# A change to a kernel

A Trainium2 kernel in raw Bass. Each change is traced through the code before it is run; then its result is given, and at the end why.

## The inputs

From the reference program:

~~~python
D_MODEL = 1024
BATCH = 1
SEQ = 256
DEPTH = 2
N_A_LAYERS = DEPTH // 2
N_B_LAYERS = DEPTH - N_A_LAYERS
CONV_WIDTH = 31
DIFF_HEADS = 8
DIFF_HEAD_DIM = 64
DIFF_V_DIM = 2 * DIFF_HEAD_DIM
ROT_DIM = DIFF_HEAD_DIM // 4
ROPE_THETA = 500000.0
Q_BLOCK = 128
MEM_TOKENS = 256
MEM_HEADS = 4
MEM_HEAD_DIM = D_MODEL // MEM_HEADS
FFN_HIDDEN = -(-(8 * D_MODEL) // (3 * 256)) * 256
RMS_EPS = 1e-6
LN_EPS = 1e-5
SUBLN_EPS = 1e-5
DEPTH_2 = 1
HEAD_DIM = 64
N_HEADS = D_MODEL // HEAD_DIM
NSA_HEADS = N_HEADS // 2
SWA_HEADS = N_HEADS - NSA_HEADS
NSA_KV = 2
NSA_GROUP = NSA_HEADS // NSA_KV
SWA_KV = 2
SWA_GROUP = SWA_HEADS // SWA_KV
MIX_WIDTH = (NSA_HEADS + SWA_HEADS) * HEAD_DIM
SWA_WINDOW = 128
NSA_WINDOW = 512
CMP_LEN = 32
CMP_STRIDE = 16
CMP_HIDDEN = 256
SLC_BLOCK = 64
SLC_TOPK = 16
NSA_BRANCHES = 3
BAND_QBLOCK = 128
SLC_QCHUNK = 64
D_FF = 2816
CONV_WIDTH_2 = 3
ROPE_THETA_2 = 10000.0
NEG = -1e30
BIG = 1e9
IN_WIDTH = int(sum(IN_SIZES))
def setup_inputs(seed=0):
    out = dict(first_inputs(seed))
    for name, value in second_inputs(seed + 1).items():
        if name != "x":
            out[name + "_2"] = value
    return out
def setup_inputs(seed=0):
    import zlib
    import numpy as np
    out = dict(_drawn_inputs(seed))
    spreads = {}
    factors = {'norm_mix': 3.047,
     'norm_mem': 8.0,
     'conv_b_pw1': 4.466,
     'conv_ln_b': 3.877,
     'kv_norm': 3.374,
     'diff_lambda_q1': 3.781,
     'diff_lambda_k1': 5.542,
     'diff_lambda_q2': 2.847,
     'diff_lambda_k2': 5.1,
     'diff_subln_g': 3.686,
     'swa_sinks_2': 4.062,
     'conv_b_2': 3.345}
    for name, (base, spread) in spreads.items():
        noise = np.random.default_rng([zlib.crc32(name.encode()), seed]).standard_normal(out[name].shape)
        drawn = base * np.exp(spread * noise) if base else spread * noise
        out[name] = __import__('jax').numpy.asarray(drawn.astype(out[name].dtype))
    for name, factor in factors.items():
        out[name] = (out[name] * factor).astype(out[name].dtype)
    return out
~~~

## The kernel

This version passes the check below. Parts that the changes do not touch are left out, as marked.

~~~python
import concourse.bass as bass
from concourse import mybir
from contextlib import ExitStack, contextmanager
import math
import numpy as np
F32 = mybir.dt.float32
F32R = mybir.dt.float32r
BF16 = mybir.dt.bfloat16
I32 = mybir.dt.int32
U32 = mybir.dt.uint32
ALU = mybir.AluOpType
ACT = mybir.ActivationFunctionType
AX_X = mybir.AxisListType.X
P = 128
D = 1024
S = 256
# ... lines 17 to 29 left out
CMP_LEN, CMP_STRIDE = 32, 16
NCMP = S // CMP_STRIDE - 1
# ... lines 32 to 41 left out
PLAN = [
    ("pw1", 8, 8), ("memk", 4, 4), ("memv", 8, 8), ("pw2", 4, 4),
    ("memq0", 4, 4), ("attn_mem0", 0, 4), ("memo0", 4, 4), ("gu0", 22, 22), ("down0", 12, 4),
    ("diffk", 4, 4), ("diffq", 4, 4), ("diffv", 4, 4), ("memk1", 4, 0), ("attn_diff", 0, 8), ("diffo", 4, 4),
    ("memq1", 4, 4), ("attn_mem1", 0, 4), ("memo1", 4, 4), ("gu1", 22, 22), ("down1", 12, 4),
    ("win", 8, 8), ("winv", 2, 2), ("cmp", 4, 2), ("attn_nsa", 0, 8), ("wout", 4, 4),
# ... lines 48 to 57 left out
NTILES = {n: t for n, t, _ in PLAN}
# ... lines 59 to 123 left out
def build(nc, weights, consts, x_in, mem_in, positions, out):
    ctx = ExitStack()
    with ctx:
        def sb(name, shape, dt=F32, where=ctx):
            return where.enter_context(nc.sbuf_tensor(name, shape, dt))
        def sem(name):
            return ctx.enter_context(nc.semaphore(name))
# ... lines 131 to 152 left out
        ones = sb("ones", [P, P])
# ... lines 154 to 185 left out
        acc = [ctx.enter_context(nc.psum_tensor(f"acc{j}", [P, 2, S], F32)) for j in range(2)]
        sc = ctx.enter_context(nc.psum_tensor("sc", [P, 4, 2 * S], F32))
        tp = ctx.enter_context(nc.psum_tensor("tp", [P, 2 * S], F32))
        st = ctx.enter_context(nc.psum_tensor("st", [P, 2 * S], F32))
        tap_sums = sc[:, 0, 0:S], sc[:, 1, 0:S]
        first_acc = tp[:, :].rearrange("p (a b) -> p a b", a=2)
        second_tp = acc[1][:, :, :].rearrange("p a b -> p (a b)")
# ... lines 193 to 198 left out
        tile_done, acc_free = sem("tile_done"), sem("acc_free")
# ... lines 200 to 204 left out
        t_done, pt_ready, pv_done = sem("t_done"), sem("pt_ready"), sem("pv_done")
# ... lines 206 to 218 left out
        sq = Steps(s_sq, [("mix0", 4), ("ln", 4), ("pw2", 4), ("memo0", 4), ("down0", 4), ("attn_diff", 8), ("diffo", 4),
                          ("memo1", 4), ("down1", 4), ("attn_nsa", 8), ("wout", 4), ("post", 4), ("down2", 4)])
# ... lines 221 to 297 left out
        ATTN = {"attn_mem0": mem_units(0), "attn_diff": diff_units(), "attn_mem1": mem_units(1),
                "attn_nsa": nsa_units()}
        CMP_UNIT = 8
        U0, n_units = {}, 0
        for name, _, _ in PLAN:
# ... lines 303 to 305 left out
        CMP_UNIT += U0["attn_nsa"]
# ... lines 307 to 314 left out
        def _(sp):
# ... lines 316 to 362 left out
        def _(pool):
# ... lines 364 to 374 left out
            with pc.loop(DC + 2, 4, 2) as i:
                for b in range(2):
                    pool.wait_ge(prod_ready, 2 * i + (b - 3))
                    n = CONV_ACT[b] // 2
                    while n > 1:
# ... lines 380 to 396 left out
        def _(pe):
# ... lines 398 to 404 left out
            def late_keys(k, part):
# ... lines 406 to 411 left out
                for c in range(4 * (part % 2), 4 * (part % 2) + 4):
                    mm = pe.matmul(acc[1][:, m, :], raw[k % 2][:, c, m * P:(m + 1) * P], MEM[:, c, :],
# ... lines 414 to 416 left out
            def whole(j, name, i, per, k, turned=False, src=None):
# ... lines 418 to 424 left out
                for m in range(2):
                    o = slice(m * P, (m + 1) * P)
                    for c in range(KC):
                        w, x = src[:, c, :], MEM[:, c, :]
                        mm = pe.matmul(acc[j][:, m, :], x[:, o] if turned else w[:, o], w if turned else x,
                                       start=c == 0, stop=c == KC - 1)
                mm.then_inc(tile_done, 1)
            def columns(j, xhi, xlo, m, ks=range(KC), turned=False, first=True, last=True, to=None):
                o = slice(m * P, (m + 1) * P)
                for k in ks:
                    w, wl, x, xl = whi[j][:, k, :], wlo[j][:, k, :], xhi[:, k, :], xlo[:, k, :]
                    a, z = first and k == ks[0], last and k == ks[-1]
                    dst = (acc[j] if to is None else to)[:, m, :]
# ... lines 438 to 490 left out
            def down(name, source):
                def group(i, g, follow=False):
                    pe.wait_ge(acc_free, 2 * i + (G0[name] + g + 1))
                    for part in range(3):
                        j = (3 * g + part) % 2
                        ks = range(8 * part, min(8 * part + 8, FC))
                        tile_in(6 * i + (L0[name] + 3 * g + part))
                        for some in (ks[:4], ks[4:]):
                            if follow:
                                pe.wait_ge(s_h, h.at(source, some[-1] // 2 + 1))
                            for m in range(2):
                                for k in some:
                                    o = slice(m * P, (m + 1) * P)
                                    mm = three(acc[g][:, m, :], whi[j][:, k - 8 * part, o], wlo[j][:, k - 8 * part, o],
                                               FH[:, k, :], FL[:, k, :], m == k == 0, m == 1 and k == FC - 1)
                        mm.then_inc(tile_done, 1)
                group(0, 0, follow=True)
                group(0, 1)
                for g in range(2):
                    group(1, g)
            def norm_stats(name, src=SQ, ready=None, chunks=DC):
                if N0[name] > 0:
                    pe.wait_ge(st_used, N0[name])
                for k in range(chunks):
                    if ready:
                        ready(k)
                    mm = pe.matmul(st[:, 0:S], ones[:, :], src[:, k, :], start=k == 0, stop=k == chunks - 1)
                mm.then_inc(stat_ready, 1)
            def norm(name, before):
                norm_stats(name, SQ, lambda k: pe.wait_ge(s_sq, sq.at(before, k // 2 + 1)) if k % 2 == 0 else None)
            def to_tokens(name):
                pe.wait_ge(st_used, N0[name] + 1)
                pe.wait_ge(acc_free, G0[{"attn1": "diffk", "pre2": "win"}[name]] + 3)
                for tt in range(NT):
                    mm = pe.matmul(st[:, tt:tt + 1], R[0:1, tt * P:(tt + 1) * P], ones[0:1, 0:1], start=True, stop=True)
                mm.then_inc(tokens_ready, 1)
            def group_stats(name, g):
                norm_name, columns_of = {"attn_diff": ("sub", lambda slot: slot), "attn_nsa": ("out2", lambda slot: slot // 4)}[name]
                slot = [u["slot"] for u in ATTN[name] if u["group"] == g][0] - (Q_SLOT if name == "attn_nsa" else 0)
                pe.wait_ge(s_sq, sq.at(name, g + 1))
                if g == 0:
                    pe.wait_ge(st_used, N0[norm_name])
                for tt in range(NT):
                    col = 2 * columns_of(slot) + tt
                    mm = pe.matmul(st[:, col:col + 1], SQ[:, slot, tt * P:(tt + 1) * P], ones[:, 0:1],
                                   start=g == tt == 0, stop=g == 7 and tt == NT - 1)
                if g == 7:
                    mm.then_inc(stat_ready, 1)
            def spread(name, jobs):
                pe.wait_ge(rt_ready, RT[name] + 1)
                for col, dst in jobs:
                    mm = pe.matmul(dst, rt[:, RT[name], col:col + 1].broadcast_to((P, P)), ident, start=True, stop=True)
                mm.then_inc(spread_ready, 1)
            def cmp_scores(n):
                banks = [sc[:, 2 * (n % 2) + m, 0:P].rearrange("p (c t k) -> p c t k", c=4, t=2) for m in range(2)]
                for c in range(4):
                    for qt in range(NT):
                        for m in range(2):
                            r = slice(64 * m, 64 * m + 64)
                            pe.matmul(banks[m][:, c, qt, 0:NCMP], A[r, Q_SLOT + c, qt * P:(qt + 1) * P], KCm[r, 0:NCMP],
                                      start=c == qt == 0, stop=False)
                for qt in range(NT):
                    for m in range(2):
                        mask = cmask_b[:, 16 * qt:16 * qt + NCMP].unsqueeze(1).broadcast_to((P, 4, NCMP))
                        mm = pe.matmul(banks[m][:, :, qt, 0:NCMP], ident_b[:, :], mask, start=False, stop=qt == NT - 1)
                return mm
            def nsa_scores(u, n):
                nk, qt, c = u["keys"], u["qt"], u["c"]
                dst = [two_branches(sc[:, 2 * (n % 2) + m, :], nk) for m in range(2)]
                for m in range(2):
                    r = slice(64 * m, 64 * m + 64)
                    pe.matmul(dst[m], A[r, Q_SLOT + c, qt * P:(qt + 1) * P], A[r, KS_SLOT:KS_SLOT + 2, 0:nk], start=True, stop=False)
                for m in range(2):
                    mm = pe.matmul(dst[m][:, :, nk - P:nk], ident_b[:, :], causal_b[:, :].unsqueeze(1).broadcast_to((P, 2, P)),
                                   start=False, stop=True)
                return mm
            def nsa_values(u):
                qt, c = u["qt"], u["c"]
                for b in range(2):
                    for kt in range(qt + 1):
                        for m in range(2):
                            r = slice(64 * m, 64 * m + 64)
                            pe.matmul(acc[0][r, 0, qt * P:(qt + 1) * P], V2[:, kt, b * P + 64 * m:][:, 0:64],
                                      PT[:, b, m * S + kt * P:][:, 0:P], start=b == kt == 0, stop=False)
                for m in range(2):
                    r = slice(64 * m, 64 * m + 64)
# ... lines 577 to 582 stand in the diff
                ends = {u["group"]: k for k, u in enumerate(units)}
                for s in range(len(units) + 3):
                    if s in steps:
                        steps[s]()
                    if s < len(units):
                        u, n = units[s], u0 + s
                        if n >= 2:
                            pe.wait_ge(exp_done, n - 1)
                        if u["kind"] == "cmp":
                            mm = cmp_scores(n)
                        elif u["kind"] == "nsa":
                            mm = nsa_scores(u, n)
                        for m, (products, masks) in enumerate(u.get("S", ())):
                            dst = sc[:, 2 * (n % 2) + m, :]
                            for k, (q, key) in enumerate(products):
                                mm = pe.matmul(dst[:, 0:u["keys"]], q, key, start=k == 0,
                                               stop=k == len(products) - 1 and not masks)
                        for m, (products, masks) in enumerate(u.get("S", ())):
                            dst = sc[:, 2 * (n % 2) + m, :]
                            for k, (mask, c0, w) in enumerate(masks):
                                mm = pe.matmul(dst[:, c0:c0 + w], ident_b[:, :], mask if w < P else mask[:, :],
                                               start=False, stop=k == len(masks) - 1)
# ... lines 605 to 610 stand in the diff
                        if u["kind"] == "cmp":
                            for qt in range(NT):
                                for m in range(2):
                                    mm = pe.transpose(tp[:, (2 * qt + m) * P:(2 * qt + m + 1) * P],
                                                      PC[:, qt, m, :, :].rearrange("p c k -> p (c k)"), ident)
                        elif u["kind"] == "nsa":
                            for b, bank in enumerate((tp[:, :], second_tp)):
                                for kt in range(u["qt"] + 1):
                                    for m in range(2):
                                        mm = pe.transpose(bank[:, m * S + kt * P:][:, 0:P],
                                                          EW[:, n % 2, m, b * u["keys"] + kt * P:][:, 0:P], ident)
                        for m, c0, w, to in u.get("T", ()):
                            mm = pe.transpose(tp[0:w, to:to + P], E[:, n % 3, m, c0:c0 + w], ident)
                        mm.then_inc(t_done, 1)
# ... lines 625 to 630 stand in the diff
                            mm = nsa_values(u)
                        for (rows, c0, w), v, (kn, p0, pw), first, last in u.get("PV", ()):
                            dst = acc[g % 2 if "mem" in name else 0][:, :, :].rearrange("p a b -> p (a b)")
                            mm = pe.matmul(dst[rows, c0:c0 + w], v, PT[0:kn, n % 2, p0:p0 + pw], start=first, stop=last)
                        mm.then_inc(pv_done, 1)
                    if s in between:
                        late_keys(*between[s])
                    if summed < 8 and s >= ends[summed] + 7 and (name == "attn_diff" or s > 10):
                        group_stats(name, summed)
                        summed += 1
                while summed < 8:
                    group_stats(name, summed)
                    summed += 1
            stage("pw1", Hhi, Hlo, source="x0", norm_name="mix0")
            pe.wait_ge(mem_loaded, 16)
            with loop(pe, 2) as i:
                for j in range(2):
                    whole(j, "memk", i, 2, j)
            def value_tile(k):
                whole(k % 2, "memv", 0, 8, k, turned=True, src=held[k % 2] if k >= 6 else None)
            def mean_of(chunks):
                for k in chunks:
                    pe.wait_ge(conv_done, 1 + k + 1)
                    mm = pe.matmul(st[:, 0:S], ones[:, :], UC[:, k, :], start=k == 0, stop=k == DC - 1)
                return mm
            for k in (0, 1, 2):
                value_tile(k)
            pe.wait_ge(st_used, N0["ln_mu"])
            mean_of(range(5))
            value_tile(3)
            mean_of((5, 6))
            value_tile(4)
            mean_of((7,)).then_inc(stat_ready, 1)
            value_tile(5)
            pe.wait_ge(squares_summed, SUMMED.index("ln_var") + 1)
            norm_stats("ln_var", chunks=2)
            for k in (6, 7):
                value_tile(k)
            stage("pw2", Ohi, Olo, source="ln")
            pe.wait_ge(consts_ready, 1)
            for layer, before in ((0, "pw2"), (1, "diffo")):
                stage(f"memq{layer}", Hhi, Hlo, source=before, norm_name=f"mem{layer}")
                pe.wait_ge(acc_free, G0[f"attn_mem{layer}"] + 2)
                attention(f"attn_mem{layer}")
                stage(f"memo{layer}", Ohi, Olo, source=f"attn_mem{layer}")
                stage(f"gu{layer}", Hhi, Hlo, source=f"memo{layer}", norm_name=f"ffn{layer}")
                down(f"down{layer}", f"gu{layer}")
                if layer == 1:
                    break
                stage("diffk", Hhi, Hlo, source="down0", norm_name="attn1")
                stage("diffq", H2hi, H2lo)
                to_tokens("attn1")
                stage("diffv", Hhi, Hlo, turned=True)
                pe.wait_ge(acc_free, G0["attn_diff"] + 2)
                pe.wait_ge(rot_used, ROT0["win"])
                attention("attn_diff", between={0: (0, 0), 1: (0, 1), 2: (0, 2), 3: (0, 3), 5: (1, 0), 7: (1, 1), 9: (1, 2), 11: (1, 3),
                                                13: (2, 0), 15: (2, 1), 17: (2, 2), 18: (2, 3)})
                for part in range(4):
                    late_keys(3, part)
                pe.wait_ge(late_free, 4)
                spread("sub", [(2 * hd + tt, sc[:, hd // 2, (hd % 2) * S + tt * P:][:, 0:P])
                               for hd in range(DIFF_HEADS) for tt in range(NT)])
                stage("diffo", Ohi, Olo, source="sub")
            stage("win", Hhi, Hlo, source="down1", norm_name="pre2")
            to_tokens("pre2")
            stage("winv", Hhi, Hlo, turned=True)
            for kv in range(2):
                pe.wait_ge(s_h, h.at("z", kv + 1))
                pe.wait_ge(acc_free, G0["cmp"] + kv + 1)
                for part in range(2):
                    tile_in(L0["cmp"] + 2 * kv + part)
                    for k in range(KC):
                        z = [FHf[:, (2 * kv + l) * 480 + (8 * part + k) * ROWS:][:, 0:ROWS] for l in range(2)]
                        mm = three(acc[kv][0:ROWS, 0, :], z[0], z[1], whi[part][:, k, :], wlo[part][:, k, :],
                                   part == k == 0, part == 1 and k == KC - 1)
                    mm.then_inc(tile_done, 1)
            def turn_hidden():
                pe.wait_ge(hid_ready, 2)
                pe.wait_ge(st_used, N0["pre2"] + 1)
                for kv in range(2):
                    for m in range(2):
                        mm = pe.transpose(st[:, (2 * kv + m) * 64:][:, 0:ROWS], SG[0:ROWS, kv, m * P:(m + 1) * P],
                                          C("ident")[0:ROWS, 0:ROWS])
                mm.then_inc(hid_turned, 1)
            def compressed():
                pe.wait_ge(hid_copied, 1)
                for hd in range(2):
                    for m in range(2):
                        pe.matmul(st[64 * hd:64 * hd + 64, S:S + NCMP], C("cmp_w2", 64 * m, 64),
                                  HCm[:, 0, m, hd, 0:NCMP], start=m == 0, stop=m == 1)
                for hd in range(2):
                    for m in range(2):
                        for c in range(4):
                            mm = pe.matmul(st[32 * c:32 * c + 32, S + P + 64 * hd:][:, 0:64], HCm[:, 1, m, hd, :],
# ... lines 725 to 727 left out
            pe.wait_ge(acc_free, G0["attn_nsa"] + 2)
            attention("attn_nsa", {3: turn_hidden, 5: compressed, 8: lambda: pe.wait_ge(cmp_ready, 1)})
# ... lines 730 to 736 left out
        def _(act):
# ... lines 738 to 794 left out
            def as_it_is(name, k):
                at = ROT_SLOT[name] + 2 * k
                act.wait_ge(tile_done, T0[name] + k + 1)
                src = first_acc if k == 0 and name != "diffq" else acc[k % 2][:, :, :]
# ... lines 799 to 808 left out
            def late_keys(k):
                act.wait_ge(tile_done, T0["memk1"] + k + 1)
                act.activation(pair(MKV, DC + 2 * k), acc[1][:, :, :], ACT.Copy).then_inc(late_free, 1)
# ... lines 812 to 842 left out
            def attention(name, steps={}):
                units, u0 = ATTN[name], U0[name]
                def copy_probabilities(u, n):
# ... lines 846 to 858 left out
                    if u["kind"] in ("mem", "diff") or u["keys"] == S:
                        w = max(to for *_, to in u["T"]) + P
# ... lines 861 to 864 left out
                for s in range(len(units) + 5):
# ... lines 866 to 894 left out
                    if s >= 5 and units[s - 5]["last"]:
# ... lines 896 to 899 left out
                        else:
                            slot = units[s - 5]["slot"]
                            to = slot - (Q_SLOT if name == "attn_nsa" else 0)
# ... lines 903 to 957 left out
            def key_tile(k):
                act.wait_ge(tile_done, T0["memk"] + k + 1)
                act.activation(pair(MKV, 2 * k), acc[k % 2][:, :, :], ACT.Copy).then_inc(acc_free, 1)
            def value_tile(k):
                act.wait_ge(tile_done, T0["memv"] + k + 1)
                act.activation(pair(MKV, 2 * DC + 2 * k), acc[k % 2][:, :, :], ACT.Copy).then_inc(acc_free, 1)
# ... lines 964 to 1001 left out
            for layer in range(2):
# ... lines 1003 to 1012 left out
                attention("attn_diff", {5: lambda: late_keys(0), 12: lambda: late_keys(1)})
# ... lines 1014 to 1041 left out
            attention("attn_nsa")
# ... lines 1043 to 1048 left out
        def _(dve):
# ... lines 1050 to 1082 left out
            def inverse_root(name, n, div, eps, dst, times=None, between=None):
                dve.wait_ge(stat_ready, N0[name] + 1)
                v, y, a = (nw[:, q, 0:n] for q in range(3))
                if times is None:
                    dve.tensor_scalar(v, st[:, 0:n], 1.0 / div, eps, op0=ALU.mult, op1=ALU.add).then_inc(st_used, 1)
                    dve.wait_ge(st_used, N0[name] + 1)
                else:
                    dve.scalar_tensor_tensor(out=v, in0=st[:, 0:n], scalar=1.0 / div, in1=times, op0=ALU.mult, op1=ALU.mult)\
# ... lines 1091 to 1116 left out
            def residual(name, per, outs, last_stage=False):
                for start, stop in ([(0, 2)] if not last_stage else [(0, 1), (1, 2)]):
                    with loop(dve, stop, start) as i:
                        for g in range(2):
# ... lines 1121 to 1127 left out
                            if name in ("wout", "down2"):
                                dve.tensor_copy(pair(M2, c), acc[g][:, :, :]).then_inc(acc_free, 1)
# ... lines 1130 to 1133 left out
                            elif name == "pw2":
                                dve.scalar_tensor_tensor(out=pair(X, c)[:, 0, :], in0=acc[g][:, 0, :], scalar=col("b_pw2", c),
                                                         in1=pair(X, c)[:, 0, :], op0=ALU.add, op1=ALU.add)
                                dve.scalar_tensor_tensor(out=pair(X, c)[:, 1, :], in0=acc[g][:, 1, :], scalar=col("b_pw2", c + 1),
                                                         in1=pair(X, c)[:, 1, :], op0=ALU.add, op1=ALU.add).then_inc(acc_free, 1)
                            else:
                                dve.tensor_tensor(out=pair(X, c), in0=acc[g][:, :, :], in1=pair(X, c), op=ALU.add)\
# ... lines 1141 to 1170 left out
            def times_r(dst, j, first=False):
                src = first_acc if first else acc[j][:, :, :]
# ... lines 1173 to 1272 left out
            def attention(name, steps={}):
                units, u0 = ATTN[name], U0[name]
                def copy_out(s):
                    if 4 <= s < len(units) + 4 and units[s - 4]["last"]:
                        n, g = u0 + s - 4, units[s - 4]["group"]
                        a = acc[(G0[name] + g) % 2 if "mem" in name else 0]
# ... lines 1279 to 1347 left out
            dve.memset(ones[:, :], 1.0)
# ... lines 1349 to 1391 left out
            def pw1_tile(t):
                tile("pw1", 0, 8, t)
                dst, src = (TU, acc[1]) if t % 2 else (TG, acc[0] if t else first_acc)
# ... lines 1395 to 1435 left out
            for p in range(4):
                u = pair(UC, 2 * p)
                ins = dve.scalar_tensor_tensor(out=u, in0=both(st[:, 0:S]), scalar=-1.0 / D, in1=u, op0=ALU.mult, op1=ALU.add)
# ... lines 1439 to 1469 left out
            def to_tokens(name):
                dve.wait_ge(tokens_ready, RT[name] - 1)
                link(dve.tensor_copy(rt[:, RT[name], 0:NT], st[:, 0:NT]))
            def values(name, dst, norm_name):
                to_tokens(norm_name)
                for start, stop in ((0, 1), (1, 2)):
                    with loop(dve, stop, start) as i:
                        for j in range(2):
                            tile(name, i, 2, j)
                            for tt in range(NT):
                                ins = dve.tensor_scalar(dst(i, j, tt), acc[j][:, tt, :], rt[:, RT[norm_name], tt:tt + 1], None, op0=ALU.mult)
# ... lines 1481 to 1484 left out
            for layer in range(2):
# ... lines 1486 to 1505 left out
                attention("attn_diff")
# ... lines 1507 to 1509 left out
                dve.wait_ge(acc_free, G0["attn_diff"] + 8 + 2)
# ... lines 1511 to 1539 left out
            out_acc(dve.tensor_tensor(out=A[:, VC_SLOT:VC_SLOT + 2, :], in0=acc[1][:, :, :], in1=both(R[:, :]), op=ALU.mult))
            ahead("win", 0, 8, 7)
            dve.wait_ge(rot_used, ROT0["win"] + 1)
            for kv, slot0 in enumerate((KC_SLOT, VC_SLOT)):
# ... lines 1544 to 1559 left out
                for tt in range(NT):
                    ins = dve.tensor_scalar(V2[:, tt, kv * S:(kv + 1) * S], acc[kv][:, tt, :], rt[:, RT["pre2"], tt:tt + 1],
# ... lines 1562 to 1571 left out
            for kv in range(2):
                ahead("cmp", 0, 4, 2 * kv)
                tile("cmp", 0, 4, 2 * kv + 1)
                out_acc(dve.tensor_copy(TG[0:ROWS, kv, 2:2 + S], acc[kv][0:ROWS, 0, :]))
                ahead("cmp", 0, 4, 2 * kv + 1)
            def copy_hidden():
                dve.wait_ge(hid_turned, 1)
                dve.memset(SG[:, :, :], 0.0)
                four = st[:, 0:S].rearrange("p (a b c) -> p a b c", a=2, b=2)
# ... lines 1581 to 1583 left out
            def compressed():
                dve.wait_ge(cmp_mm, 1)
                dve.tensor_copy(KCm[:, 0:NCMP], st[:, S:S + NCMP])
                dve.tensor_copy(VCm[:, :], st[:, S + P:2 * S]).then_inc(cmp_ready, 1)
            dve.wait_ge(s_taken, taken.at("gates"))
            attention("attn_nsa", {4: copy_hidden, 6: compressed})
            norm_columns("out2", 4, D // 2, RMS_EPS)
            dve.wait_ge(spread_ready, RT["out2"] + 1)
            dve.wait_ge(acc_free, G0["attn_nsa"] + 8 + 2)
# ... lines 1593 to 1679 left out
def packed_constants(w, rows):
# ... lines 1681 to 1716 left out
    ends = np.arange(NCMP) * CMP_STRIDE + CMP_LEN - 1
    for tt in range(NT):
        cm[:, tt, :NCMP] = np.where(ends[None, :] <= (tt * P + p)[:, None], 0, NEG)
# ... lines 1720 to 1726 left out
    return np.concatenate([parts[name] for name, _ in CONSTS], 1)
# ... lines 1728 to 1743 left out
~~~

## The check

Each version is built for the chip and then run in the instruction-level simulator with its race detector on. The run must end, and the outputs must be finite and agree with the reference within bounds. A version can fail by a data race, a semaphore race, a deadlock, NaN or inf, wrong values, a read of memory that it has not written, or a refusal by the build. The simulator fills memory that was never written with NaN and refuses most reads of bytes that still belong to an earlier tile.

## Change 1, to the kernel above

~~~diff
--- before.py
+++ after.py
@@ -577,6 +577,10 @@
                     mm = pe.matmul(acc[0][r, 0, qt * P:(qt + 1) * P], VCm[32 * c:32 * c + 32, 64 * m:64 * m + 64],
                                    CT[32 * c:32 * c + 32, (2 * qt + m) * P:(2 * qt + m + 1) * P], start=False, stop=True)
                 return mm
+            CMP_STEP = 9
+            def meanwhile(n):
+                for _ in range(n):
+                    pe.matmul(acc[0][:, 1, 0:P], ones[:, :], ones[:, :], start=True, stop=True)
             def attention(name, steps={}, between={}):
                 units, u0 = ATTN[name], U0[name]
                 summed = 8 if "mem" in name else 0
@@ -605,6 +609,8 @@
                         mm.then_inc(s_done, 1)
                     if 2 <= s < len(units) + 2:
                         u, n = units[s - 2], u0 + s - 2
+                        if name == "attn_nsa" and s >= CMP_STEP:
+                            meanwhile(4)
                         pe.wait_ge(p_ready, n + 1)
                         if n >= 1:
                             pe.wait_ge(pt_ready, n)
@@ -625,6 +631,8 @@
                     if s >= 3 and units[s - 3]["kind"] != "cmp":
                         u, n = units[s - 3], u0 + s - 3
                         g = G0[name] + u["group"]
+                        if name == "attn_nsa" and s >= CMP_STEP:
+                            meanwhile(3)
                         pe.wait_ge(pt_ready, n + 1)
                         pe.wait_ge(acc_free, g + (1 if "mem" in name else 2))
                         if u["kind"] == "nsa":
~~~

### Trace

1. The hunks in order.
 - Hunk 1 adds `CMP_STEP = 9` and `meanwhile(n)`, which issues n fp32 matmuls `ones` x `ones` into `acc[0][:, 1, 0:P]` with `start=True, stop=True`. They have no wait and no increment.
 - Hunk 2 puts `meanwhile(4)` before `pe.wait_ge(p_ready, n + 1)` when `name == "attn_nsa" and s >= CMP_STEP`.
 - Hunk 3 puts `meanwhile(3)` before the waits on `pt_ready` and `acc_free` of the value products, under the same condition.

2. Operands and shape. `ones` is `[P, P]` fp32 in SBUF, filled by `dve.memset(ones[:, :], 1.0)` and already read by `norm_stats` as a stationary operand. The output is 128 x 128 fp32, 512 bytes per partition. Both operands start at partition 0. Legal for TensorE.

3. Which bank is it? `acc` is `[P, 2, S]` F32: 2 x 256 x 4 = 2048 bytes per partition, exactly one bank. `acc[0][:, 1, 0:P]` is columns 256 to 383. `nsa_values` writes `acc[0][r, 0, qt * P:(qt + 1) * P]`, columns 0 to 255. The bytes are disjoint, the bank is the same, and all four quadrants are written.

4. Does `start=True` spoil an open accumulation? The Trainium skill's PSUM page says that such a matmul clears the has_written bits over the whole bank in the quadrants it writes, leaving data alone. In `nsa_values` each unit opens with `start=b == kt == 0` and ends with the `VCm` products within one call, and no `meanwhile` lies inside that call. Its sums are therefore complete before the bits are cleared. For the other units the flags come from `first, last` in `u["PV"]`, whose construction is left out; no loss can be shown there.

5. Which units run around step 9? `CMP_UNIT = 8` is an index inside `attn_nsa`, so units 0 to 7 come before the compressed unit, and `nsa` units follow. `nsa` units are split by `qt`; eight groups are spread over the remaining units. The value products of every non-mem unit go to `acc[0]`, by `nsa_values` or by `acc[g % 2 if "mem" in name else 0]`. So the bank is reused by each group in turn.

6. Who reads that bank? DVE's `copy_out(s)` takes `a = acc[(G0[name] + g) % 2 if "mem" in name else 0]` for `units[s - 4]["last"]`, so `acc[0]`. Its read instruction is left out, but PE's own guard, `pe.wait_ge(acc_free, g + (1 if "mem" in name else 2))`, is the hand-back before the next group writes the bank.

7. Is the filler ordered after that copy? Take a last unit k. PE issues its products at s = k + 3 and ends with `mm.then_inc(pv_done, 1)`. At s = k + 4 PE passes `pe.wait_ge(exp_done, n - 1)` with n = u0 + k + 4, which needs the exponential of unit k + 2 and nothing of the copy of unit k. Then `meanwhile(4)` runs. Both `p_ready` and `acc_free` come after it. For s = 9, unit 5's products were issued at s = 8; if two units make a group, unit 5 ends group 2. The same exposure holds at later ends except the last, whichever parity the groups have.

8. Could `exp_done` imply the copy indirectly? ACT's epilogue works on `units[s - 5]`, so by the exponential of unit k + 2 it has needed at most units about k - 4 or k - 3. The copy of unit k is later. No printed wait orders it.

9. Hunk 3 repeats the exposure: `meanwhile(3)` stands ahead of the `acc_free` wait, so at the first unit of a new group the old group's copy may still be reading. The `p_ready` and previous `pt_ready` waits concern other units' probabilities, and no printed line shows that they cover that copy.

10. Do disjoint columns save it? The PSUM page states that a TensorE write and a VectorE read in one bank and quadrant collide even at disjoint columns, raising an error and corrupting reads. Different bytes do not close this.

11. Hang or semaphore trouble: `meanwhile` changes no count, and PE order keeps all waits. Neither arises. The values in columns 256 to 383 are finite (128.0).

12. Forecast: the filler writes the `acc[0]` bank while DVE may still be copying a finished group out, with the guarding `acc_free` wait placed later. A PSUM bank conflict is expected first; a pass would need the check to compare only bytes.

Verdict before the run: it fails with a data race (chance of passing: 17 in 100).

### Result

The version failed with a data race.

~~~text
PsumBankConflict: PSUM bank conflict (core 0): DVE READ(acc0) and the earlier PE WRITE(acc0) both use PSUM bank 0, partitions 0-31, and nothing orders them: the earlier instruction is PE instruction #6512 and engine DVE is only synchronized with PE instructions through #6504.
Prior Instruction I-5462 :  PE Matmult out=[dt.float32@acc0_set+256:[[512, 128], [1, 128]]] in=[dt.float32@ones_set:[[128, 128], [1, 128]], dt.float32@ones_set:[[128, 128], [1, 128]]] start_tensor_calc=True stop_tensor_calc=True tile_size=(128, 128) tile_position=(0, 0) 
Current Instruction I-11393 : DVE TensorCopy wait:S[pv_done]>=30 out=[dt.float32@A_set+2048:[[5632, 128], [1, 256]]] in=[dt.float32@acc0_set:[[512, 128], [1, 256]]]  update:S[acc_free]++1
~~~

## Trying a fix

Steps 7 and 9 found it: DVE's `TensorCopy` of `acc0`, waiting `pv_done` >= 30, covers PE only through #6504; filler #6512 lies beyond. Fillers need banks PE already holds: `tp` after `pt_ready`, `acc[0]` after `acc_free`. Both call sites need mending.

~~~diff
--- before.py
+++ after.py
@@ -579,7 +579,7 @@
                 return mm
             CMP_STEP = 9
-            def meanwhile(n):
+            def meanwhile(n, dst):
                 for _ in range(n):
-                    pe.matmul(acc[0][:, 1, 0:P], ones[:, :], ones[:, :], start=True, stop=True)
+                    pe.matmul(dst, ones[:, :], ones[:, :], start=True, stop=True)
             def attention(name, steps={}, between={}):
                 units, u0 = ATTN[name], U0[name]
@@ -610,9 +610,9 @@
                     if 2 <= s < len(units) + 2:
                         u, n = units[s - 2], u0 + s - 2
-                        if name == "attn_nsa" and s >= CMP_STEP:
-                            meanwhile(4)
-                        pe.wait_ge(p_ready, n + 1)
                         if n >= 1:
                             pe.wait_ge(pt_ready, n)
+                        if name == "attn_nsa" and s >= CMP_STEP:
+                            meanwhile(4, tp[:, 0:P])
+                        pe.wait_ge(p_ready, n + 1)
                         if u["kind"] == "cmp":
                             for qt in range(NT):
@@ -632,8 +632,8 @@
                         u, n = units[s - 3], u0 + s - 3
                         g = G0[name] + u["group"]
+                        pe.wait_ge(acc_free, g + (1 if "mem" in name else 2))
                         if name == "attn_nsa" and s >= CMP_STEP:
-                            meanwhile(3)
+                            meanwhile(3, acc[0][:, 1, 0:P])
                         pe.wait_ge(pt_ready, n + 1)
-                        pe.wait_ge(acc_free, g + (1 if "mem" in name else 2))
                         if u["kind"] == "nsa":
                             mm = nsa_values(u)
~~~

The first filler now follows the hand-back of `tp` and precedes transposes that overwrite it; the second follows the hand-back of `acc[0]` and precedes that unit's products. No count changes, and the swapped waits stand together, so no deadlock appears. The risks are a left-out reader of `tp` that only `p_ready` ordered, and left-out `PV` flags that carry a sum across units. Both seem unlikely. Chance of passing: 84 in 100.

The patched version passed the check.

The run confirms the patched version, which was not run on a chip. It cures the fault: each filler follows its bank's hand-back. The fillers no longer span the `pt_ready` wait in hunk 2 or the `acc_free` wait in hunk 3. At the second site they cover little: the transposes of the same step already waited for that `pt_ready` count, except in the last step. Neither site was tested alone; the `PV` flags remain left out.

## Why change 1 failed

The deciding rule is from the Trainium skill's PSUM page: a TensorE write and a VectorE read in one bank and quadrant collide even at disjoint columns. The checker applies it too. A chip would be harmed whenever the two accesses overlap in time: error 1004 and wrong reads. Before the change, each write of `acc[0]` printed in `attention` came after `acc_free`.

The trace in hindsight. Steps 7 and 10 decided it, and both hold. The wait arithmetic in step 7 recounts correctly: `n - 1` with n = u0 + k + 4 covers unit k + 2.

The message settles step 6, whose read was left out, and shows that no left-out wait orders the pair.

Step 5's order of unit kinds, step 7's "if two units make a group" and step 8's account of the ACT epilogue rested on left-out lines. Step 5 is wrong to spread the eight groups over the units after the compressed one only: `g = G0[name] + u["group"]` gives the earlier units groups too, and step 7 itself lets unit 5 end one. The cause does not turn on this. The second exposure, `meanwhile(3)` in step 9, was not run on its own; the patched version places that filler after `acc_free`.

To carry over. When filler matmuls are added to a PSUM bank and quadrant that another engine evacuates, check that each is ordered against that evacuation, here by standing after the wait that hands the bank back, since unused columns of that bank give no protection; if the filler sets `start=True`, check also which accumulations in its bank are still open.
